# A change to a kernel

A Trainium2 kernel in Tile for eight cores. Each change is traced through the code before it is run; then its result is given, and at the end why.

## The inputs

From the reference program:

~~~python
D_MODEL = 2048
BATCH = 1
SEQ = 256
DEPTH = 1
N_META = 16
BLOCK = 128
PAD = BLOCK - N_META
ATT_WIDTH = D_MODEL // 2
ATT_HEAD_DIM = 64
ATT_Q_HEADS = ATT_WIDTH // ATT_HEAD_DIM
ATT_KV_HEADS = 2
ATT_GROUP = ATT_Q_HEADS // ATT_KV_HEADS
ATT_KV_WIDTH = ATT_KV_HEADS * ATT_HEAD_DIM
WINDOW = 128
ROPE_THETA = 10000.0
RET_WIDTH = D_MODEL - ATT_WIDTH
RET_HEAD_DIM = 256
RET_HEADS = RET_WIDTH // RET_HEAD_DIM
MIX_WIDTH = ATT_WIDTH + RET_WIDTH
SPLITS = [ATT_WIDTH,
          ATT_WIDTH + ATT_KV_WIDTH,
          ATT_WIDTH + 2 * ATT_KV_WIDTH,
          ATT_WIDTH + 2 * ATT_KV_WIDTH + RET_WIDTH,
          ATT_WIDTH + 2 * ATT_KV_WIDTH + 2 * RET_WIDTH,
          ATT_WIDTH + 2 * ATT_KV_WIDTH + 3 * RET_WIDTH]
IN_COLS = ATT_WIDTH + 2 * ATT_KV_WIDTH + 4 * RET_WIDTH
PEER_HEADS = 8
PEER_N_KEYS = 128
PEER_N_EXPERTS = PEER_N_KEYS * PEER_N_KEYS
PEER_D_KEY = 256
PEER_HALF = PEER_D_KEY // 2
PEER_TOPK = 16
PEER_TOKEN_BLOCK = 128
LN_EPS = 1e-5
def setup_float32(seed: int = 0) -> dict:
    key = jax.random.key(0)
    ks = jax.random.split(key, 16)
    nrm = lambda k, shape: jax.random.normal(k, shape, jnp.float32)
    x = nrm(ks[0], (BATCH, SEQ, D_MODEL))
    meta_tokens = nrm(ks[1], (N_META, D_MODEL))
    ln_in_g = 1.0 + 0.02 * nrm(ks[2], (D_MODEL,))
    ln_in_b = 0.02 * nrm(ks[3], (D_MODEL,))
    beta = DEEPNORM_BETA
    col_scale = jnp.concatenate([
        jnp.ones((ATT_WIDTH + ATT_KV_WIDTH,), jnp.float32),
        jnp.full((ATT_KV_WIDTH,), beta, jnp.float32),
        jnp.ones((2 * RET_WIDTH,), jnp.float32),
        jnp.full((RET_WIDTH,), beta, jnp.float32),
        jnp.ones((RET_WIDTH,), jnp.float32)])
    w_in = nrm(ks[4], (DEPTH, D_MODEL, IN_COLS)) * (D_MODEL ** -0.5) * col_scale
    att_sinks = 0.5 * nrm(ks[5], (DEPTH, ATT_Q_HEADS))
    w_out = nrm(ks[6], (DEPTH, MIX_WIDTH, D_MODEL)) * (MIX_WIDTH ** -0.5) * beta
    ln_mix_g = 1.0 + 0.02 * nrm(ks[7], (DEPTH, D_MODEL))
    ln_mix_b = 0.02 * nrm(ks[8], (DEPTH, D_MODEL))
    peer_wq = nrm(ks[9], (DEPTH, D_MODEL, PEER_HEADS * PEER_D_KEY)) * (D_MODEL ** -0.5)
    peer_subkeys = nrm(ks[10], (DEPTH, PEER_HEADS, 2, PEER_N_KEYS, PEER_HALF)) * (PEER_HALF ** -0.5)
    peer_u = nrm(ks[11], (DEPTH, PEER_N_EXPERTS, D_MODEL)) * (D_MODEL ** -0.5)
    peer_v = nrm(ks[12], (DEPTH, PEER_N_EXPERTS, D_MODEL)) * beta
    ln_ffn_g = 1.0 + 0.02 * nrm(ks[13], (DEPTH, D_MODEL))
    ln_ffn_b = 0.02 * nrm(ks[14], (DEPTH, D_MODEL))
    return {"x": x, "meta_tokens": meta_tokens, "ln_in_g": ln_in_g, "ln_in_b": ln_in_b,
            "w_in": w_in, "att_sinks": att_sinks, "w_out": w_out,
            "ln_mix_g": ln_mix_g, "ln_mix_b": ln_mix_b,
            "peer_wq": peer_wq, "peer_subkeys": peer_subkeys, "peer_u": peer_u, "peer_v": peer_v,
            "ln_ffn_g": ln_ffn_g, "ln_ffn_b": ln_ffn_b}
def setup_float32(seed=0):
    import zlib
    import numpy as np
    out = dict(_drawn_inputs(seed))
    spreads = {}
    factors = {'att_sinks': 8.0, 'ln_ffn_g': 2.779, 'ln_ffn_b': 2.788}
    for name, (base, spread) in spreads.items():
        noise = np.random.default_rng([zlib.crc32(name.encode()), seed]).standard_normal(out[name].shape)
        drawn = base * np.exp(spread * noise) if base else spread * noise
        out[name] = __import__('jax').numpy.asarray(drawn.astype(out[name].dtype))
    for name, factor in factors.items():
        out[name] = (out[name] * factor).astype(out[name].dtype)
    return out
def setup_inputs():
    return {k: jnp.asarray(v).astype(jnp.bfloat16) for k, v in setup_float32(0).items()}
~~~

## The kernel

This version passes the check below. Lines that stand in the diff are not repeated here, as marked.

~~~python
import ml_dtypes
import numpy as np
import concourse.bass as bass
import concourse.tile as tile
from concourse import mybir
BF = mybir.dt.bfloat16
F32 = mybir.dt.float32
U32 = mybir.dt.uint32
A = mybir.AluOpType
AF = mybir.ActivationFunctionType
AX = mybir.AxisListType
GROUPS = [list(range(8))]
ALL = ("core_a", "core_b", "hbm")
ALPHA = 2.0 ** 0.25
EPS = 1e-5
def input_shard_spec():
    return {
        "att_sinks": (None, ALL),
        "peer_wq": (None, None, ALL),
        "peer_subkeys": (None, ALL, None, None, None),
        "peer_u": (None, ALL, None),
        "peer_v": (None, ALL, None),
    }
def _tables():
    bf = ml_dtypes.bfloat16
    ident = np.eye(128, dtype=np.float32)
    sel = np.zeros((128, 8, 128), np.float32)
    for j in range(2):
        for q in range(4):
            for r in range(8):
                for i in range(16):
                    sel[r * 16 + i, j * 4 + q, q * 32 + j * 16 + i] = 1.0
    perm = np.zeros((128, 128), np.float32)
    for h in range(2):
        for d in range(32):
            perm[64 * h + d + 32, 64 * h + d] = -1.0
            perm[64 * h + d, 64 * h + d + 32] = 1.0
    quarter = np.zeros((128, 128), np.float32)
    for q in range(4):
        quarter[q, 32 * q:32 * q + 32] = 1.0
    q = np.arange(128)
    mask = np.full((128, 400), -1e30, np.float32)
    qp, kp = q[:, None] + 16, np.arange(144)[None, :]
    d = qp - kp
    mask[:, :144][(d >= 0) & (d < 128)] = 0.0
# ... lines 46 to 52 stand in the diff
        return (inv[rows][:, None] * pos[None, :]).astype(np.float32)
    aa = angles(64, np.arange(128) % 32)
    ar = angles(256, np.arange(128))
    blk = np.zeros((128, 128), np.float32)
    for p in range(128):
        blk[p, p % 32::32] = 0.25
    cf = np.concatenate([np.cos(aa), np.sin(aa), np.cos(ar), np.sin(ar), blk], 1).astype(np.float32)
    dec = np.zeros((4, 128, 640), np.float32)
    for h in range(4):
        g = 1.0 - 2.0 ** (-5.0 - h)
        for col, (k0, kn, q0, qn) in zip((0, 256, 512), ((0, 16, 16, 256), (16, 128, 16, 256), (144, 128, 144, 128))):
            rel = (q0 + np.arange(qn))[None, :] - (k0 + np.arange(kn))[:, None]
            dec[h, :kn, col:col + qn] = np.where(rel >= 0, np.exp(np.maximum(rel, 0) * np.log(g)), 0.0) / 16.0
    pc = np.zeros((8, 128, 4), np.float32)
    for c in range(8):
        pc[c, :, 0] = 16.0 * c
# ... lines 69 to 78 stand in the diff
    pc_d = nc.inline_tensor(pc_np, name="ccore")
    x = ins["x"][0]
    w_in, w_out, wq = ins["w_in"][0], ins["w_out"][0], ins["peer_wq"][0]
    sk = ins["peer_subkeys"][0, 0]
    u, v = ins["peer_u"][0], ins["peer_v"][0]
    out = outs[0][0]
    dma = nc.sync.dma_start
    def vec(k):
        return ins[k][0] if len(ins[k].shape) == 2 else ins[k][:]
    p0_cm = tc.sbuf_pool(name="p0", bufs=1)
    p0 = p0_cm.__enter__()
    stage_cm = tc.tile_pool(name="stage", bufs=4, side="right")
# ... lines 91 to 119 stand in the diff
    wrq = early.tile([128, 16, 256], BF, name="wrq")
# ... lines 121 to 154 stand in the diff
        rs = p0.tile([128, 1], F32, name=f"rs_{name}")
        nc.gpsimd.tensor_tensor(rs[:n, :], ve[:n, :], neghalf[:n, :], A.pow)
        return rs
    gbc = p0.tile([128, 2, 16], F32, name="gbc")
    hT = early.tile([128, 16, 272], BF, name="hT")
    def normalise(t, n, name):
        st = early.tile([128, 4, 6], F32, name=f"st_{name}")
        for k in range(4):
            nc.vector.bn_stats(st[:n, k, :], t[:, 512 * k:512 * k + 512])
        mv = early.tile([128, 2], F32, name=f"mv_{name}")
# ... lines 165 to 187 stand in the diff
        for c in range(16):
            nc.tensor.matmul(ps[:, :n], lhsT=w_ap(c), rhs=hT[:, c, c0:], start=c == 0, stop=c == 15)
        raw = early.tile([128, 272], BF, name=f"raw_{name}")
        nc.scalar.copy(raw[:, :n], ps[:, :n])
        rot = mm([128, 272])
        nc.tensor.matmul(rot[:, :n], lhsT=perm, rhs=raw[:, :n], start=True, stop=True)
        a = early.tile([128, 272], F32, name="ra", tag="ra")
        b = early.tile([128, 272], F32, name="rb", tag="rb")
        nc.vector.tensor_tensor(a[:, :n], ps[:, :n], cosa[:, c0:], A.mult)
        nc.vector.tensor_tensor(b[:, :n], rot[:, :n], sina[:, c0:], A.mult)
# ... lines 198 to 247 stand in the diff
        nc.tensor.matmul(sc[:, 0:144], lhsT=qT[hs, 0:128], rhs=kT[hs, 0:144], start=True, stop=True)
        nc.tensor.matmul(sc[:, 144:400], lhsT=qT[hs, 128:256], rhs=kT[hs, 16:272], start=True, stop=True)
        ss = early.tile([128, 400], F32, name=f"ss{h}")
        nc.vector.scalar_tensor_tensor(ss[:], sc[:], 0.125, mask, A.mult, A.add)
        p = early.tile([128, 400], BF, name=f"p{h}")
        sm = early.tile([128, 12], F32, name=f"sm{h}")
        for j, (a, b) in enumerate(((0, 144), (144, 400))):
            nc.vector.reduce_max(sm[:, j:j + 1], ss[:, a:b], axis=AX.X)
        nc.vector.tensor_scalar(sm[:, 2:4], sm[:, 0:2], sinkf[:, h:h + 1], -1.0, A.max, A.mult)
        for j, (a, b) in enumerate(((0, 144), (144, 400))):
            nc.scalar.activation(p[:, a:b], ss[:, a:b], AF.Exp, bias=sm[:, 2 + j:3 + j], accum_out=sm[:, 4 + j:5 + j])
            nc.scalar.activation(sm[:, 6 + j:7 + j], sinkf[:, h:h + 1], AF.Exp, bias=sm[:, 2 + j:3 + j])
        nc.vector.tensor_tensor(sm[:, 8:10], sm[:, 4:6], sm[:, 6:8], A.add)
# ... lines 261 to 266 stand in the diff
            nc.tensor.transpose(pt[:, 1 + k, :], p[:, 16 + 128 * k:144 + 128 * k], ident)
# ... lines 268 to 287 stand in the diff
        if j:
            pieces.append((vn[2][:, 0:256], at[:, 512:640]))
        for k, (vv, aa) in enumerate(pieces):
            nc.tensor.matmul(ps[:], lhsT=aa, rhs=vv, start=k == 0, stop=k == len(pieces) - 1)
        st = early.tile([128, 6], F32, name=f"gst{j}")
        mv = early.tile([128, 2], F32, name=f"gmv{j}")
        nc.vector.bn_stats(st[:], ps[:])
        nc.vector.bn_aggr(mv[:], st[:])
        rs = rsqrt_eps(mv[:, 1:2], 128, f"gn{j}")
# ... lines 297 to 334 stand in the diff
                inc = cc.remote_dma_broadcast_einops(recv[j][:], part[j][:], remote_sem=sem, rearrange="R (S p) f -> S (R p) f")
                cc.wait_inc(sem, inc, acquire=[recv[j][:]])
    def fold(recv):
        ps = mm([128, 512])
        for j in range(2):
# ... lines 340 to 370 stand in the diff
    h1t = [late.tile([128, 16, 32], BF, name=f"h1t{k}", tag=f"ht{k}") for k in range(2)]
    h1g = [late.tile([128, 8, 16, 32], BF, name=f"h1g{k}", tag="h1hi" if k == 0 else "aT") for k in range(2)]
    for k in range(2):
# ... lines 374 to 414 stand in the diff
        nc.tensor.transpose(ps[:, k, :], skr[:, k, :], ident)
    nc.vector.tensor_copy(skT[:], ps[:])
    qh = late.tile([128, 2, 256], BF, name="qh", tag="ht0")
    ql = late.tile([128, 2, 256], BF, name="ql", tag="ht1")
    qps = [mm([128, 256]) for _ in range(2)]
# ... lines 420 to 426 stand in the diff
    iota16 = late.tile([128, 16], F32, name="iota16")
    nc.gpsimd.iota(iota16[:], pattern=[[1, 16]], base=0, channel_multiplier=0, allow_small_or_imprecise_dtypes=True)
    iota_i2 = late.tile([128, 128, 16], BF, name="iota_i2")
    nc.gpsimd.iota(iota_i2[:], pattern=[[1, 128], [0, 16]], base=0, channel_multiplier=0, allow_small_or_imprecise_dtypes=True)
    iota_m = p0.tile([128, 16, 128], BF, name="iota_m", tag="part0")
    nc.gpsimd.iota(iota_m[:], pattern=[[1, 16], [0, 128]], base=0, channel_multiplier=0, allow_small_or_imprecise_dtypes=True)
    routes = []
    for j in range(2):
        js = slice(128 * j, 128 * j + 128)
        sps = mm([128, 2, 128])
        for p in range(2):
            for k, qq in enumerate((qh, ql)):
                nc.tensor.matmul(sps[:, p, :], lhsT=qq[:, p, js], rhs=skT[:, p, :], start=k == 0, stop=k == 1)
        s0 = late.tile([128, 2, 128], F32, name="s0", tag="s0")
        nc.vector.tensor_copy(s0[:], sps[:])
        s1 = late.tile([128, 2, 128], F32, name="s1", tag="scr")
        tv = late.tile([128, 2, 16], F32, name="tv", tag="tv")
        ti = late.tile([128, 2, 16], U32, name="ti", tag="ti")
        for p in range(2):
            nc.vector.max(tv[:, p, 0:8], s0[:, p, :])
            nc.vector.match_replace(s1[:, p, :], tv[:, p, 0:8], s0[:, p, :], -3.0e38)
            nc.vector.max(tv[:, p, 8:16], s1[:, p, :])
            nc.vector.max_index(ti[:, p, 0:8], tv[:, p, 0:8], s0[:, p, :])
            nc.vector.max_index(ti[:, p, 8:16], tv[:, p, 8:16], s1[:, p, :])
        tif = late.tile([128, 2, 16], F32, name="tif", tag="tif")
        nc.vector.tensor_copy(tif[:], ti[:])
        cand = late.tile([128, 16, 16], F32, name="cand", tag="cand")
        nc.vector.tensor_tensor(cand[:], tv[:, 0, :].unsqueeze(2).to_broadcast([128, 16, 16]), tv[:, 1, :].unsqueeze(1).to_broadcast([128, 16, 16]), A.add)
        cf2 = cand[:].rearrange("p a b -> p (a b)")
        cand1 = late.tile([128, 256], F32, name="cand1", tag="scr")
        fv = late.tile([128, 16], F32, name="fv", tag="fv")
        fi = late.tile([128, 16], U32, name="fi", tag="fi")
# ... lines 459 to 464 stand in the diff
        nc.vector.tensor_single_scalar(ab[:, 0, :], fi[:], 4, A.logical_shift_right)
        nc.vector.tensor_single_scalar(ab[:, 1, :], fi[:], 15, A.bitwise_and)
        abf = late.tile([128, 2, 16], F32, name="abf", tag="abf")
        nc.vector.tensor_copy(abf[:], ab[:])
        pkt = late.tile([128, 3, 16], BF, name="pkt", tag="pkt")
        idf = late.tile([128, 2, 16], F32, name="idf", tag="idf")
        for p in range(2):
            oh = late.tile([128, 16, 16], F32, name="oh", tag="scr")
            nc.vector.tensor_tensor(oh[:], abf[:, p, :].unsqueeze(2).to_broadcast([128, 16, 16]), iota16[:].unsqueeze(1).to_broadcast([128, 16, 16]), A.is_equal)
# ... lines 474 to 483 stand in the diff
        for k in range(3):
            nc.tensor.transpose(tp[:, k, :], pkt[:, k, :], ident)
        rsend = late.tile([16, 384], BF, name=f"rsend{j}")
        nc.vector.tensor_copy(rsend[:], tp[:].rearrange("p a b -> p (a b)"))
        rt = late.tile([128, 384], BF, name=f"rt_{j}")
        with tc.collective(replica_groups=GROUPS, shared_outs=[rt[:]], sems=1) as cc:
            (sem,) = cc.sems
            inc = cc.remote_dma_broadcast_einops(rt[:], rsend[:], remote_sem=sem, repeat="R p f -> S (R p) f")
# ... lines 492 to 534 stand in the diff
        inc = cc.remote_dma_broadcast_einops(every[:], yb[:], remote_sem=sem, repeat="R p f -> S p R f")
# ... lines 536 to 540 stand in the diff
~~~

## The check

Each version is built for the chip and then run in the instruction-level simulator with its race detector on. The run must end, and the outputs must be finite and agree with the reference within bounds. A version can fail by a data race, a semaphore race, a deadlock, NaN or inf, wrong values, a read of memory that it has not written, or a refusal by the build. The simulator fills memory that was never written with NaN and refuses most reads of bytes that still belong to an earlier tile. Tile gives a tile its slot at its first write; tiles of one tag take their slots in the order in which the code first writes them, while other ready work may be reordered; a deadlock over slots is found when the kernel is built.

## Change 1, to the kernel above

~~~diff
--- before.py
+++ after.py
@@ -46,7 +46,7 @@
     qp, kp = q[:, None] + 144, np.arange(256)[None, :] + 16
     d = qp - kp
     mask[:, 144:][(d >= 0) & (d < 128)] = 0.0
-    cb = np.concatenate([ident, sel.reshape(128, 1024), perm, quarter, mask], 1).astype(bf)
+    cb = np.concatenate([perm, quarter, mask, sel.reshape(128, 1024)], 1).astype(bf)
     pos = np.arange(272, dtype=np.float32)
     def angles(dh, rows):
         inv = (10000.0 ** (-np.arange(0, dh, 2, dtype=np.float32) / np.float32(dh))).astype(np.float32)
@@ -69,10 +69,11 @@
         pc[c, :, 1] = 1.0 - c % 2
         pc[c, :, 2] = c % 2
         pc[c, :, 3] = -0.5
-    return cb, cf, dec, pc
+    return ident.astype(bf), cb, cf, dec, pc
 def kernel(tc, ins, outs):
     nc = tc.nc
-    cb_np, cf_np, dec_np, pc_np = _tables()
+    id_np, cb_np, cf_np, dec_np, pc_np = _tables()
+    id_d = nc.inline_tensor(id_np, name="cid")
     cb_d = nc.inline_tensor(cb_np, name="cbf")
     cf_d = nc.inline_tensor(cf_np, name="cfp")
     dec_d = nc.inline_tensor(dec_np, name="cdec")
@@ -91,29 +92,41 @@
     stage = stage_cm.__enter__()
     tr_cm = tc.psum_pool(name="ptr", bufs=2)
     ptr = tr_cm.__enter__()
-    mm_cm = tc.psum_pool(name="pmm", bufs=6)
+    mm_cm = tc.psum_pool(name="pmm", bufs=4)
     pmm = mm_cm.__enter__()
+    putr_cm = tc.psum_pool(name="putr", bufs=2)
+    putr = putr_cm.__enter__()
     early_cm = tc.sbuf_pool(name="early", bufs=1)
     early = early_cm.__enter__()
     def mm(shape, dtype=F32):
         return pmm.tile(shape, dtype, name="mm", tag="mm")
-    def tr(shape):
-        return ptr.tile(shape, BF, name="tr", tag="tr")
-    xt = [p0.tile([128, 2048], BF, name=f"x{k}", tag=f"ut{15 - k}") for k in range(2)]
-    xm = p0.tile([16, 2048], BF, name="xm", tag="ut13")
-    dma(out=xt[0][:], in_=x[0:128, :])
-    cb = p0.tile([128, cb_np.shape[1]], BF, name="cb")
-    dma(out=cb[:], in_=cb_d[:, :])
+    def tr(shape, dtype=BF):
+        return ptr.tile(shape, dtype, name="tr", tag="tr")
+    def wide(name, tag):
+        return p0.tile([128, 2048], BF, name=name, tag=tag)
+    pid = nc.sync.partition_id()
+    hd, kv = pid // 2, pid // 4
+    wr = w_in.rearrange("(c p) n -> p c n", p=128)
+    order = tc.manual_schedule(engines={mybir.EngineType.SP})
+    order.__enter__()
+    xt = [wide(f"x{k}", f"recv{k}") for k in range(2)]
+    xm = p0.tile([16, 2048], BF, name="xm", tag="wqB")
+    for h in range(2):
+        dma(out=xt[0][:, 1024 * h:1024 * h + 1024], in_=x[0:128, 1024 * h:1024 * h + 1024])
+    dma(out=xm[:], in_=ins["meta_tokens"][:, :])
+    ident_t = p0.tile([128, 128], BF, name="ident")
+    dma(out=ident_t[:], in_=id_d[:, :])
+    for h in range(2):
+        dma(out=xt[1][:, 1024 * h:1024 * h + 1024], in_=x[128:256, 1024 * h:1024 * h + 1024])
     gbrow = p0.tile([16, 2, 128], BF, name="gbrow")
     dma(out=gbrow[:, 0, :], in_=ins["ln_in_g"].rearrange("(c p) -> c p", p=128))
     dma(out=gbrow[:, 1, :], in_=ins["ln_in_b"].rearrange("(c p) -> c p", p=128))
-    dma(out=xt[1][:], in_=x[128:256, :])
-    dma(out=xm[:], in_=ins["meta_tokens"][:, :])
-    ident, perm, quarter, mask = cb[:, 0:128], cb[:, 1152:1280], cb[:, 1280:1408], cb[:, 1408:1808]
-    sel = cb[:, 128:1152].rearrange("p (a b) -> p a b", a=8)
-    pid = nc.sync.partition_id()
-    hd, kv = pid // 2, pid // 4
-    wr = w_in.rearrange("(c p) n -> p c n", p=128)
+    un = []
+    def load_u(m):
+        t = stage.tile([128, 2048], BF, name="un")
+        dma(out=t[:], in_=u[128 * m:128 * m + 128, :])
+        un.append(t)
+    load_u(0)
     wak = early.tile([128, 16, 64], BF, name="wak")
     waq = early.tile([128, 16, 128], BF, name="waq")
     wrk = early.tile([128, 16, 256], BF, name="wrk")
@@ -121,34 +134,49 @@
     wnat = early.tile([128, 16, 448], BF, name="wnat")
     dma(out=wak[:], in_=wr[:, :, bass.ds(kv * 64 + 1024, 64)])
     dma(out=waq[:], in_=wr[:, :, bass.ds(pid * 128, 128)])
+    load_u(1)
+    cb = p0.tile([128, cb_np.shape[1]], BF, name="cb")
+    dma(out=cb[:, 0:656], in_=cb_d[:, 0:656])
     cf = p0.tile([128, cf_np.shape[1]], F32, name="cf")
     dma(out=cf[:], in_=cf_d[:, :])
+    dma(out=wrk[:], in_=wr[:, :, bass.ds(hd * 256 + 2304, 256)])
     pc = p0.tile([128, 4], F32, name="pc")
     dma(out=pc[:], in_=pc_d[bass.ds(pid, 1), :, :].rearrange("a p f -> (a p) f"))
-    dma(out=wrk[:], in_=wr[:, :, bass.ds(hd * 256 + 2304, 256)])
+    sink = p0.tile([128, 2], BF, name="sink")
+    dma(out=sink[:], in_=ins["att_sinks"][:, :].to_broadcast([128, 2]))
     dma(out=wrq[:], in_=wr[:, :, bass.ds(hd * 256 + 1280, 256)])
-    dec = early.tile([128, 640], F32, name="dec")
-    dma(out=dec[:], in_=dec_d[bass.ds(hd, 1), :, :].rearrange("a p f -> (a p) f"))
+    load_u(2)
     dma(out=wnat[:, :, 256:320], in_=wr[:, :, bass.ds(kv * 64 + 1152, 64)])
     dma(out=wnat[:, :, 0:256], in_=wr[:, :, bass.ds(hd * 256 + 3328, 256)])
     dma(out=wnat[:, :, 320:448], in_=wr[:, :, bass.ds(pid * 128 + 4352, 128)])
-    sink = p0.tile([128, 2], BF, name="sink")
-    dma(out=sink[:], in_=ins["att_sinks"][:, :].to_broadcast([128, 2]))
+    dec = early.tile([128, 640], F32, name="dec")
+    dma(out=dec[:], in_=dec_d[bass.ds(hd, 1), :, :].rearrange("a p f -> (a p) f"))
+    load_u(3)
+    wo = [early.tile([128, 2048], BF, name=f"wo{k}") for k in range(2)]
+    dma(out=wo[0][:], in_=w_out[bass.ds(pid * 128, 128), :])
+    dma(out=wo[1][:], in_=w_out[bass.ds(pid * 128 + 1024, 128), :])
+    dma(out=cb[:, 656:1680], in_=cb_d[:, 656:1680])
     xo = early.tile([128, 512], BF, name="xo")
     for q in range(4):
         dma(out=xo[32 * q:32 * q + 32, :], in_=x[bass.ds(pid * 32, 32), 512 * q:512 * q + 512])
-    gv = early.tile([4, 6, 512], BF, name="gv")
+    gv = [p0.tile([4, 3, 512], BF, name=f"gv{k}", tag=f"part{k}") for k in range(2)]
     for n, k in enumerate(("ln_in_g", "ln_in_b", "ln_mix_g", "ln_mix_b", "ln_ffn_g", "ln_ffn_b")):
-        dma(out=gv[:, n, :], in_=vec(k).rearrange("(q f) -> q f", q=4))
-    wo = [p0.tile([128, 2048], BF, name=f"wo{k}", tag=f"ut{11 + k}") for k in range(2)]
-    dma(out=wo[0][:], in_=w_out[bass.ds(pid * 128, 128), :])
-    dma(out=wo[1][:], in_=w_out[bass.ds(pid * 128 + 1024, 128), :])
+        dma(out=gv[n // 3][:, n % 3, :], in_=vec(k).rearrange("(q f) -> q f", q=4))
     skr = p0.tile([128, 2, 128], BF, name="skr")
     dma(out=skr[:], in_=sk.rearrange("a n c -> n a c"))
+    wq_r = wq.rearrange("(c p) n -> p c n", p=128)
+    wqs = [p0.tile([128, 8, 256], BF, name=f"wqs{k}", tag=f"wq{'AB'[k]}") for k in range(2)]
+    for k in range(2):
+        dma(out=wqs[k][:], in_=wq_r[:, 8 * k:8 * k + 8, :])
+    ident = ident_t[:]
+    perm, quarter, mask = cb[:, 0:128], cb[:, 128:256], cb[:, 256:656]
+    sel = cb[:, 656:1680].rearrange("p (a b) -> p a b", a=8)
     cosa, sina, cosr, sinr = (cf[:, 272 * k:272 * k + 272] for k in range(4))
     blk = cf[:, 1088:1216]
     neghalf = p0.tile([128, 1], F32, name="neghalf")
     nc.vector.memset(neghalf[:], -0.5)
+    ebase = p0.tile([128, 16], F32, name="ebase")
+    nc.vector.memset(ebase[:], float(np.exp(np.float64(1.0))))
     def rsqrt_eps(var_ap, n, name):
         ve = p0.tile([128, 1], F32, name=f"ve_{name}")
         nc.vector.tensor_scalar(ve[:n, :], var_ap, EPS, None, A.add)
@@ -165,23 +193,55 @@
         nc.vector.bn_aggr(mv[:n, :], st[:n, :, :])
         rs = rsqrt_eps(mv[:n, 1:2], n, name)
         nc.vector.tensor_scalar(t[:], t[:], mv[:n, 0:1], rs[:n, :], A.subtract, A.mult)
+    def normalise_act(t, n, name):
+        junk = p0.tile([16, 2048], BF, name="junk", tag="gb")
+        mv = early.tile([128, 8], F32, name=f"mv_{name}")
+        nc.scalar.activation(junk[:n, :], t[:], AF.Square, accum_out=mv[:n, 0:1])
+        nc.scalar.activation(junk[:n, :], t[:], AF.Identity, accum_out=mv[:n, 1:2])
+        nc.gpsimd.tensor_scalar(mv[:n, 2:4], mv[:n, 0:2], 1.0 / 2048, None, A.mult)
+        nc.gpsimd.tensor_tensor(mv[:n, 4:5], mv[:n, 3:4], mv[:n, 3:4], A.mult)
+        nc.gpsimd.tensor_tensor(mv[:n, 5:6], mv[:n, 2:3], mv[:n, 4:5], A.subtract)
+        nc.gpsimd.tensor_scalar(mv[:n, 5:6], mv[:n, 5:6], EPS, None, A.add)
+        nc.gpsimd.tensor_tensor(mv[:n, 6:7], mv[:n, 5:6], neghalf[:n, :], A.pow)
+        nc.gpsimd.tensor_tensor(mv[:n, 7:8], mv[:n, 3:4], mv[:n, 6:7], A.mult)
+        nc.gpsimd.tensor_scalar(mv[:n, 7:8], mv[:n, 7:8], -1.0, None, A.mult)
+        nc.scalar.activation(t[:], t[:], AF.Identity, bias=mv[:n, 7:8], scale=mv[:n, 6:7])
+    uT = []
+    evac = [0]
+    def transpose_u(m):
+        ut = p0.tile([128, 16, 128], BF, name="ut", tag=f"ut{m}")
+        uT.append(ut)
+        for b in range(2):
+            ps = putr.tile([128, 8, 128], BF, name="ups")
+            for c in range(8):
+                s = 1024 * b + 128 * c
+                nc.tensor.transpose(ps[:, c, :], un[m][:, s:s + 128], ident)
+            if evac[0] % 3 == 2:
+                nc.vector.tensor_copy(ut[:, 8 * b:8 * b + 8, :], ps[:])
+            else:
+                nc.scalar.copy(ut[:, 8 * b:8 * b + 8, :], ps[:])
+            evac[0] += 1
+        if m + 4 < 16:
+            load_u(m + 4)
     normalise(xt[0], 128, "x0")
-    g_ps = tr([128, 2, 16])
+    normalise_act(xm, 16, "xm")
+    normalise(xt[1], 128, "x1")
+    hps = [mm([128, 3, 272], BF) for _ in range(4)] + [tr([128, 3, 272]), tr([128, 1, 272])]
+    for c in range(16):
+        nc.tensor.transpose(hps[c // 3][:, c % 3, 16:144], xt[0][:, 128 * c:128 * c + 128], ident)
+    for c in range(16):
+        nc.tensor.transpose(hps[c // 3][:, c % 3, 0:16], xm[:, 128 * c:128 * c + 128], ident[:16, :16])
+    g_ps = putr.tile([128, 2, 16], BF, name="ups")
     for k in range(2):
         nc.tensor.transpose(g_ps[:, k, :], gbrow[:, k, :], ident[:16, :16])
     nc.vector.tensor_copy(gbc[:], g_ps[:])
-    normalise(xm, 16, "xm")
-    normalise(xt[1], 128, "x1")
     for c in range(16):
-        ps = tr([128, 272])
-        s = slice(128 * c, 128 * c + 128)
-        nc.tensor.transpose(ps[:, 0:16], xm[:, s], ident[:16, :16])
-        nc.tensor.transpose(ps[:, 16:144], xt[0][:, s], ident)
-        nc.tensor.transpose(ps[:, 144:272], xt[1][:, s], ident)
+        nc.tensor.transpose(hps[c // 3][:, c % 3, 144:272], xt[1][:, 128 * c:128 * c + 128], ident)
+        ps = hps[c // 3][:, c % 3, :]
         if c % 2:
-            nc.scalar.activation(hT[:, c, :], ps[:], AF.Identity, bias=gbc[:, 1, c:c + 1], scale=gbc[:, 0, c:c + 1])
+            nc.scalar.activation(hT[:, c, :], ps, AF.Identity, bias=gbc[:, 1, c:c + 1], scale=gbc[:, 0, c:c + 1])
         else:
-            nc.vector.tensor_scalar(hT[:, c, :], ps[:], gbc[:, 0, c:c + 1], gbc[:, 1, c:c + 1], A.mult, A.add)
+            nc.vector.tensor_scalar(hT[:, c, :], ps, gbc[:, 0, c:c + 1], gbc[:, 1, c:c + 1], A.mult, A.add)
     def rope_att(w_ap, c0, name):
         n = 272 - c0
         ps = mm([128, 272])
@@ -198,50 +258,15 @@
         r = early.tile([128, 272], BF, name=f"rope_{name}")
         nc.vector.tensor_tensor(r[:, :n], a[:, :n], b[:, :n], A.add)
         return r
-    ak2 = p0.tile([128, 16, 128], BF, name="ak2", tag="ut10")
+    ak2 = p0.tile([128, 16, 128], BF, name="ak2", tag="wqA")
     for k in range(2):
         nc.gpsimd.tensor_copy(ak2[:, :, 64 * k:64 * k + 64], wak[:])
+    transpose_u(0)
     kT = rope_att(lambda c: ak2[:, c, :], 0, "k")
     qT = rope_att(lambda c: waq[:, c, :], 16, "q")
-    def rope_ret(w, c0, name):
-        n = 272 - c0
-        p1, p2 = mm([128, 272]), mm([128, 272])
-        for e, ps in enumerate((p1, p2)):
-            for c in range(16):
-                nc.tensor.matmul(ps[:, :n], lhsT=w[:, c, 128 * e:128 * e + 128], rhs=hT[:, c, c0:], start=c == 0, stop=c == 15)
-        t = [early.tile([128, 272], F32, name=f"rt{k}", tag=f"rt{k}") for k in range(4)]
-        nc.vector.tensor_tensor(t[0][:, :n], p1[:, :n], cosr[:, c0:], A.mult)
-        nc.vector.tensor_tensor(t[1][:, :n], p2[:, :n], sinr[:, c0:], A.mult)
-        nc.vector.tensor_tensor(t[2][:, :n], p2[:, :n], cosr[:, c0:], A.mult)
-        nc.vector.tensor_tensor(t[3][:, :n], p1[:, :n], sinr[:, c0:], A.mult)
-        r = early.tile([128, 2, 272], BF, name=f"rret_{name}")
-        nc.vector.tensor_tensor(r[:, 0, :n], t[0][:, :n], t[1][:, :n], A.subtract)
-        nc.vector.tensor_tensor(r[:, 1, :n], t[2][:, :n], t[3][:, :n], A.add)
-        return r
-    rk = rope_ret(wrk, 0, "k")
-    rq = rope_ret(wrq, 16, "q")
-    spans = ((0, 16), (16, 128), (144, 128))
-    vn = []
-    gate = []
-    for k, (t0, n) in enumerate(spans):
-        ps = mm([128, 448])
-        cols = 320 if k == 0 else 448
-        for c in range(16):
-            nc.tensor.matmul(ps[:n, :cols], lhsT=hT[:, c, t0:t0 + n], rhs=wnat[:, c, :cols], start=c == 0, stop=c == 15)
-        vt = early.tile([128, 320], BF, name=f"vn{k}")
-        nc.scalar.copy(vt[:n, :], ps[:n, 0:320])
-        vn.append(vt)
-        if k:
-            th = early.tile([128, 128], F32, name=f"th{k}")
-            nc.scalar.activation(th[:], ps[:, 320:448], AF.Tanh, scale=0.5)
-            nc.vector.tensor_scalar(th[:], th[:], 0.5, 0.5, A.mult, A.add)
-            gt = early.tile([128, 128], F32, name=f"gt{k}")
-            nc.vector.tensor_tensor(gt[:], ps[:, 320:448], th[:], A.mult)
-            gate.append(gt)
     sinkf = p0.tile([128, 2], F32, name="sinkf")
     nc.vector.tensor_copy(sinkf[:], sink[:])
-    mixT = early.tile([128, 2, 256], BF, name="mixT")
-    o_att = mm([128, 256])
+    probs = []
     for h in range(2):
         hs = slice(64 * h, 64 * h + 64)
         sc = mm([128, 400])
@@ -261,6 +286,59 @@
         nc.vector.reciprocal(sm[:, 10:12], sm[:, 8:10])
         for j, (a, b) in enumerate(((0, 144), (144, 400))):
             nc.vector.tensor_scalar(p[:, a:b], p[:, a:b], sm[:, 10 + j:11 + j], None, A.mult)
+        probs.append(p)
+    def rope_ret(w, c0, name):
+        n = 272 - c0
+        p1, p2 = mm([128, 272]), mm([128, 272])
+        for e, ps in enumerate((p1, p2)):
+            for c in range(16):
+                nc.tensor.matmul(ps[:, :n], lhsT=w[:, c, 128 * e:128 * e + 128], rhs=hT[:, c, c0:], start=c == 0, stop=c == 15)
+        t = [early.tile([128, 272], F32, name=f"rt{k}", tag=f"rt{k}") for k in range(4)]
+        nc.vector.tensor_tensor(t[0][:, :n], p1[:, :n], cosr[:, c0:], A.mult)
+        nc.vector.tensor_tensor(t[3][:, :n], p1[:, :n], sinr[:, c0:], A.mult)
+        nc.vector.tensor_tensor(t[1][:, :n], p2[:, :n], sinr[:, c0:], A.mult)
+        nc.vector.tensor_tensor(t[2][:, :n], p2[:, :n], cosr[:, c0:], A.mult)
+        r = early.tile([128, 2, 272], BF, name=f"rret_{name}")
+        nc.vector.tensor_tensor(r[:, 0, :n], t[0][:, :n], t[1][:, :n], A.subtract)
+        nc.vector.tensor_tensor(r[:, 1, :n], t[2][:, :n], t[3][:, :n], A.add)
+        return r
+    rk = rope_ret(wrk, 0, "k")
+    transpose_u(1)
+    rq = rope_ret(wrq, 16, "q")
+    spans = ((0, 16), (16, 128), (144, 128))
+    at = early.tile([128, 640], BF, name="at")
+    for (t0, n), (c0, q0, qn) in zip(spans, ((0, 0, 256), (256, 0, 256), (512, 128, 128))):
+        ps = mm([128, 256])
+        for e in range(2):
+            nc.tensor.matmul(ps[:n, :qn], lhsT=rk[:, e, t0:t0 + n], rhs=rq[:, e, q0:q0 + qn], start=e == 0, stop=e == 1)
+        nc.vector.tensor_tensor(at[:n, c0:c0 + qn], ps[:n, :qn], dec[:n, c0:c0 + qn], A.mult)
+    transpose_u(2)
+    vn = []
+    gate = [None]
+    for k, (t0, n) in enumerate(spans):
+        ps = mm([128, 448])
+        cols = 320 if k == 0 else 448
+        for c in range(16):
+            nc.tensor.matmul(ps[:n, :cols], lhsT=hT[:, c, t0:t0 + n], rhs=wnat[:, c, :cols], start=c == 0, stop=c == 15)
+        vt = early.tile([128, 320], BF, name=f"vn{k}")
+        nc.scalar.copy(vt[:n, :], ps[:n, 0:320])
+        vn.append(vt)
+        if k:
+            th = early.tile([128, 128], F32, name=f"th{k}")
+            nc.scalar.activation(th[:], ps[:, 320:448], AF.Tanh, scale=0.5)
+            nc.vector.tensor_scalar(th[:], th[:], 0.5, 0.5, A.mult, A.add)
+            gt = early.tile([128, 128], F32, name=f"gt{k}")
+            nc.vector.tensor_tensor(gt[:], ps[:, 320:448], th[:], A.mult)
+            gate.append(gt)
+    transpose_u(3)
+    transpose_u(4)
+    mixT = early.tile([128, 2, 2, 8, 16], BF, name="mixT")
+    def by_tile(ap):
+        return ap.rearrange("p (s j i) -> p j s i", s=8, j=2)
+    o_att = mm([128, 256])
+    for h in range(2):
+        hs = slice(64 * h, 64 * h + 64)
+        p = probs[h]
         pt = tr([128, 4, 128])
         nc.tensor.transpose(pt[:16, 0, :], p[:, 0:16], ident)
         for k in range(3):
@@ -268,20 +346,16 @@
         ptm = early.tile([16, 128], BF, name=f"ptm{h}")
         pts = early.tile([128, 3, 128], BF, name=f"pts{h}")
         nc.vector.tensor_copy(ptm[:], pt[:16, 0, :])
-        nc.scalar.copy(pts[:], pt[:, 1:4, :])
+        nc.vector.tensor_copy(pts[:], pt[:, 1:4, :])
         vs = slice(256, 320)
         nc.tensor.matmul(o_att[hs, 0:128], lhsT=vn[0][:16, vs], rhs=ptm[:], start=True, stop=False)
         nc.tensor.matmul(o_att[hs, 0:128], lhsT=vn[1][:, vs], rhs=pts[:, 0, :], start=False, stop=True)
         nc.tensor.matmul(o_att[hs, 128:256], lhsT=vn[1][:, vs], rhs=pts[:, 1, :], start=True, stop=False)
         nc.tensor.matmul(o_att[hs, 128:256], lhsT=vn[2][:, vs], rhs=pts[:, 2, :], start=False, stop=True)
-    nc.vector.tensor_copy(mixT[:, 0, :], o_att[:])
-    at = early.tile([128, 640], BF, name="at")
-    for (t0, n), (c0, q0, qn) in zip(spans, ((0, 0, 256), (256, 0, 256), (512, 128, 128))):
-        ps = mm([128, 256])
-        for e in range(2):
-            nc.tensor.matmul(ps[:n, :qn], lhsT=rk[:, e, t0:t0 + n], rhs=rq[:, e, q0:q0 + qn], start=e == 0, stop=e == 1)
-        nc.vector.tensor_tensor(at[:n, c0:c0 + qn], ps[:n, :qn], dec[:n, c0:c0 + qn], A.mult)
-    rT = tr([128, 2, 128])
+    nc.vector.tensor_copy(mixT[:, 0, :, :, :], by_tile(o_att[:]))
+    transpose_u(5)
+    transpose_u(6)
+    rT = tr([128, 256])
     for j in range(2):
         ps = mm([128, 256])
         pieces = [(vn[0][:16, 0:256], at[:16, 128 * j:128 * j + 128]), (vn[1][:, 0:256], at[:, 256 + 128 * j:384 + 128 * j])]
@@ -297,38 +371,34 @@
         o1 = early.tile([128, 128], F32, name=f"o1_{j}")
         nc.vector.tensor_scalar(o1[:], ps[:, 0:128], pc[:, 1:2], None, A.mult)
         nc.vector.scalar_tensor_tensor(o1[:], ps[:, 128:256], pc[:, 2:3], o1[:], A.mult, A.add)
-        nc.vector.tensor_scalar(o1[:], o1[:], mv[:, 0:1], rs[:], A.subtract, A.mult)
+        nc.vector.scalar_tensor_tensor(o1[:], o1[:], mv[:, 0:1], gate[1 + j][:], A.subtract, A.mult)
         ob = early.tile([128, 128], BF, name=f"ob_{j}")
-        nc.vector.tensor_tensor(ob[:], o1[:], gate[j][:], A.mult)
-        nc.tensor.transpose(rT[:, j, :], ob[:], ident)
-    nc.vector.tensor_copy(mixT[:, 1, :], rT[:].rearrange("p a b -> p (a b)"))
-    h_own = early.tile([128, 512], F32, name="h_own")
-    gb = p0.tile([128, 6, 512], BF, name="gb")
-    for n in range(6):
-        ps = mm([128, 512])
-        nc.tensor.matmul(ps[:], lhsT=quarter[:4, :], rhs=gv[:, n, :], start=True, stop=True)
-        nc.scalar.copy(gb[:, n, :], ps[:])
-    def ln_own(src, dst, n, name):
+        nc.vector.tensor_scalar(ob[:], o1[:], rs[:], None, A.mult)
+        nc.tensor.transpose(rT[:, 128 * j:128 * j + 128], ob[:], ident)
+    nc.vector.tensor_copy(mixT[:, 1, :, :, :], by_tile(rT[:]))
+    gb = p0.tile([128, 6, 512], BF, name="gb", tag="gb")
+    def load_gb(rows):
+        for n in rows:
+            ps = mm([128, 512])
+            nc.tensor.matmul(ps[:], lhsT=quarter[:4, :], rhs=gv[n // 3][:, n % 3, :], start=True, stop=True)
+            nc.scalar.copy(gb[:, n, :], ps[:])
+    def ln_own(src, tmp, dst, n, name):
         st = p0.tile([128, 6], F32, name=f"ost_{name}")
-        mv = p0.tile([128, 4], F32, name=f"omv_{name}")
+        mv = p0.tile([128, 2], F32, name=f"omv_{name}")
         nc.vector.bn_stats(st[:], src[:])
-        nc.vector.bn_aggr(mv[:, 0:2], st[:])
-        nc.vector.tensor_tensor(mv[:, 2:3], mv[:, 0:1], mv[:, 0:1], A.mult)
-        nc.vector.tensor_tensor(mv[:, 1:2], mv[:, 1:2], mv[:, 2:3], A.add)
+        nc.vector.bn_aggr(mv[:], st[:])
+        nc.vector.scalar_tensor_tensor(mv[:, 1:2], mv[:, 0:1], mv[:, 0:1], mv[:, 1:2], A.mult, A.add)
         ps = mm([128, 2])
-        nc.tensor.matmul(ps[:], lhsT=blk, rhs=mv[:, 0:2], start=True, stop=True)
+        nc.tensor.matmul(ps[:], lhsT=blk, rhs=mv[:], start=True, stop=True)
         m2 = p0.tile([128, 4], F32, name=f"om2_{name}")
         nc.vector.tensor_copy(m2[:, 0:2], ps[:])
-        nc.vector.tensor_tensor(m2[:, 2:3], m2[:, 0:1], m2[:, 0:1], A.mult)
-        nc.vector.tensor_tensor(m2[:, 3:4], m2[:, 1:2], m2[:, 2:3], A.subtract)
-        rs = rsqrt_eps(m2[:, 3:4], 128, f"o{name}")
-        nc.vector.tensor_scalar(dst[:], src[:], m2[:, 0:1], rs[:], A.subtract, A.mult)
-        nc.vector.tensor_tensor(dst[:], dst[:], gb[:, n, :], A.mult)
-        nc.vector.tensor_tensor(dst[:], dst[:], gb[:, n + 1, :], A.add)
-    ln_own(xo, h_own, 0, "in")
-    def token_cols(ap, j):
-        return ap.rearrange("p (s j i) -> p j s i", s=8, j=2)[:, j, :, :]
-    def exchange_add(part, recv, name):
+        nc.vector.scalar_tensor_tensor(m2[:, 2:3], m2[:, 0:1], m2[:, 0:1], m2[:, 1:2], A.mult, A.subtract)
+        nc.vector.tensor_scalar(m2[:, 3:4], m2[:, 2:3], -1.0, EPS, A.mult, A.add)
+        rs = p0.tile([128, 1], F32, name=f"ors_{name}")
+        nc.gpsimd.tensor_tensor(rs[:], m2[:, 3:4], neghalf[:], A.pow)
+        nc.vector.scalar_tensor_tensor(tmp[:], src[:], m2[:, 0:1], gb[:, n, :], A.subtract, A.mult)
+        nc.vector.scalar_tensor_tensor(dst[:], tmp[:], rs[:], gb[:, n + 1, :], A.mult, A.add)
+    def exchange_add(part, recv):
         for j in range(2):
             with tc.collective(replica_groups=GROUPS, shared_outs=[recv[j][:]], sems=1) as cc:
                 (sem,) = cc.sems
@@ -340,31 +410,30 @@
             for q in range(4):
                 nc.tensor.matmul(ps[:], lhsT=sel[:, 4 * j + q, :], rhs=recv[j][:, 512 * q:512 * q + 512], start=j + q == 0, stop=j * 4 + q == 7)
         return ps
-    def wide(name, j):
-        return p0.tile([128, 2048], BF, name=f"{name}{j}", tag=f"{name}{j}")
-    part = [wide("part", j) for j in range(2)]
-    recv = [wide("recv", j) for j in range(2)]
-    mixP = early.tile([128, 2, 2, 128], BF, name="mixP")
-    for k in range(2):
-        for j in range(2):
-            nc.vector.tensor_copy(mixP[:, k, j, :].rearrange("p (s i) -> p s i", s=8), token_cols(mixT[:, k, :], j))
+    h_own = early.tile([128, 512], F32, name="h_own")
+    part = [wide(f"mp{j}", f"part{j}") for j in range(2)]
+    recv = [wide(f"mr{j}", f"recv{j}") for j in range(2)]
+    load_gb(range(6))
+    ln_own(xo, h_own, h_own, 0, "in")
     for j in range(2):
         for d in range(4):
             ps = mm([128, 512])
             for k in range(2):
-                nc.tensor.matmul(ps[:], lhsT=mixP[:, k, j, :], rhs=wo[k][:, 512 * d:512 * d + 512], start=k == 0, stop=k == 1)
+                nc.tensor.matmul(ps[:], lhsT=mixT[:, k, j, :, :].rearrange("p s i -> p (s i)"), rhs=wo[k][:, 512 * d:512 * d + 512], start=k == 0, stop=k == 1)
             if d % 2:
                 nc.vector.tensor_copy(part[j][:, 512 * d:512 * d + 512], ps[:])
             else:
                 nc.scalar.copy(part[j][:, 512 * d:512 * d + 512], ps[:])
-    exchange_add(part, recv, "mix")
+    for m in range(7, 10):
+        transpose_u(m)
+    exchange_add(part, recv)
     pre = p0.tile([128, 512], F32, name="pre")
     nc.vector.scalar_tensor_tensor(pre[:], h_own[:], ALPHA, fold(recv)[:], A.mult, A.add)
     early_cm.__exit__(None, None, None)
     late_cm = tc.tile_pool(name="late", bufs=1, reuse_waits="tile")
     late = late_cm.__enter__()
     h1 = p0.tile([128, 512], F32, name="h1")
-    ln_own(pre, h1, 2, "mix")
+    ln_own(pre, pre, h1, 2, "mix")
     h1b = [late.tile([128, 512], BF, name=f"h1b{k}") for k in range(2)]
     nc.vector.tensor_copy(h1b[0][:], h1[:])
     nc.vector.tensor_tensor(h1b[1][:], h1[:], h1b[0][:], A.subtract)
@@ -374,41 +443,18 @@
         ps = tr([128, 4, 128])
         for f in range(4):
             nc.tensor.transpose(ps[:, f, :], h1b[k][:, 128 * f:128 * f + 128], ident)
-        for f in range(4):
-            nc.vector.tensor_copy(h1t[k][:].rearrange("p (q f) t -> p f q t", f=4)[:, f, :, :], ps[:, f, :].rearrange("p (q t) -> p q t", q=4))
+        nc.vector.tensor_copy(h1t[k][:].rearrange("p (q f) t -> p f q t", f=4), ps[:].rearrange("p f (q t) -> p f q t", q=4))
         with tc.collective(replica_groups=GROUPS, shared_outs=[h1g[k][:]], sems=1) as cc:
             (sem,) = cc.sems
             inc = cc.remote_dma_broadcast_einops(h1g[k][:].rearrange("p r c t -> p r (c t)"), h1t[k][:].rearrange("p c t -> p (c t)"), remote_sem=sem, repeat="R p f -> S p R f")
             cc.wait_inc(sem, inc, acquire=[h1g[k][:]])
     def h1m(k, c):
         return h1g[k][:, :, c, :].rearrange("p r (j i) -> p j r i", j=2)
-    wqs = p0.tile([128, 16, 256], BF, name="wqs", tag="wqA")
-    dma(out=wqs[:], in_=wq.rearrange("(c p) n -> p c n", p=128))
-    uT = []
-    ev = 0
-    for m in range(16):
-        ut = p0.tile([128, 16, 128], BF, name="ut", tag=f"ut{m}")
-        uT.append(ut)
-        un = stage.tile([128, 2048], BF, name="un")
-        dma(out=un[:], in_=u[128 * m:128 * m + 128, :])
-        for b in range(2):
-            ps = tr([128, 8, 128])
-            for c in range(8):
-                s = 1024 * b + 128 * c
-                nc.tensor.transpose(ps[:, c, :], un[:, s:s + 128], ident)
-            if ev % 5 in (1, 3):
-                nc.scalar.copy(ut[:, 8 * b:8 * b + 8, :], ps[:])
-            else:
-                nc.vector.tensor_copy(ut[:, 8 * b:8 * b + 8, :], ps[:])
-            ev += 1
+    for m in range(10, 16):
+        transpose_u(m)
     stage_cm.__exit__(None, None, None)
     stage2_cm = tc.tile_pool(name="stage2", bufs=1, side="right", reuse_waits="tile")
     stage2 = stage2_cm.__enter__()
-    vt = []
-    for m in range(16):
-        t = (late if m < 12 else stage2).tile([128, 2048], BF, name=f"v{m}")
-        dma(out=t[:], in_=v[128 * m:128 * m + 128, :])
-        vt.append(t)
     skT = late.tile([128, 2, 128], BF, name="skT")
     ps = tr([128, 2, 128])
     for k in range(2):
@@ -420,7 +466,7 @@
     for k in range(2):
         for p in range(2):
             for c in range(16):
-                nc.tensor.matmul(qps[p][:], lhsT=wqs[:, c, 128 * p:128 * p + 128], rhs=h1m(k, c), start=k + c == 0, stop=k == 1 and c == 15)
+                nc.tensor.matmul(qps[p][:], lhsT=wqs[c // 8][:, c % 8, 128 * p:128 * p + 128], rhs=h1m(k, c), start=k + c == 0, stop=k == 1 and c == 15)
     for p in range(2):
         nc.scalar.copy(qh[:, p, :], qps[p][:])
         nc.vector.tensor_tensor(ql[:, p, :], qps[p][:], qh[:, p, :], A.subtract)
@@ -459,6 +505,10 @@
         nc.vector.max(fv[:, 0:8], cf2)
         nc.vector.match_replace(cand1[:], fv[:, 0:8], cf2, -3.0e38)
         nc.vector.max(fv[:, 8:16], cand1[:])
+        sm = late.tile([128, 4], F32, name="rsm", tag="rsm")
+        ge = late.tile([128, 16], F32, name="ge", tag="ge")
+        nc.vector.tensor_scalar(ge[:], fv[:], fv[:, 0:1], None, A.subtract)
+        nc.gpsimd.tensor_tensor(ge[:], ebase[:], ge[:], A.pow)
         nc.vector.max_index(fi[:, 0:8], fv[:, 0:8], cf2)
         nc.vector.max_index(fi[:, 8:16], fv[:, 8:16], cand1[:])
         ab = late.tile([128, 2, 16], U32, name="ab", tag="ab")
@@ -474,10 +524,7 @@
             nc.vector.tensor_tensor(oh[:], oh[:], tif[:, p, :].unsqueeze(1).to_broadcast([128, 16, 16]), A.mult)
             nc.vector.reduce_sum(idf[:, p, :], oh[:], axis=AX.X)
         nc.vector.tensor_copy(pkt[:, 0:2, :], idf[:])
-        sm = late.tile([128, 4], F32, name="rsm", tag="rsm")
-        ge = late.tile([128, 16], F32, name="ge", tag="ge")
-        nc.vector.tensor_scalar(sm[:, 0:1], fv[:, 0:1], -1.0, None, A.mult)
-        nc.scalar.activation(ge[:], fv[:], AF.Exp, bias=sm[:, 0:1], accum_out=sm[:, 1:2])
+        nc.vector.reduce_sum(sm[:, 1:2], ge[:], axis=AX.X)
         nc.vector.reciprocal(sm[:, 2:3], sm[:, 1:2])
         nc.vector.tensor_scalar(pkt[:, 2, :], ge[:], sm[:, 2:3], None, A.mult)
         tp = tr([16, 3, 128])
@@ -492,43 +539,53 @@
             cc.wait_inc(sem, inc, acquire=[rt[:]])
         routes.append(rt)
     aT = late.tile([128, 16, 2, 128], BF, name="aT", tag="aT")
+    vt = []
+    for m in range(8):
+        t = (stage2 if m < 4 else late).tile([128, 2048], BF, name=f"v{m}")
+        dma(out=t[:], in_=v[128 * m:128 * m + 128, :])
+        vt.append(t)
     for m in range(16):
         ps = mm([128, 256])
         for c in range(16):
             nc.tensor.matmul(ps[:], lhsT=uT[m][:, c, :], rhs=h1m(0, c), start=c == 0, stop=c == 15)
         nc.scalar.activation(aT[:, m, :, :].rearrange("p a b -> p (a b)"), ps[:], AF.Gelu)
-    am = p0.tile([128, 2, 16, 128], BF, name="am", tag="wqA")
+        if m < 8:
+            t = p0.tile([128, 2048], BF, name=f"v{m + 8}", tag=f"ut{m}")
+            dma(out=t[:], in_=v[128 * (m + 8):128 * (m + 9), :])
+            vt.append(t)
+    am = late.tile([128, 2, 16, 128], BF, name="am")
     for j in range(2):
         rt = routes[j]
         i1l = late.tile([128, 128], BF, name=f"i1l{j}")
         nc.vector.tensor_scalar(i1l[:], rt[:, 0:128], pc[:, 0:1], None, A.subtract)
         nc.vector.tensor_tensor(am[:, j, :, :], i1l[:].unsqueeze(1).to_broadcast([128, 16, 128]), iota_m[:], A.is_equal)
         nc.vector.tensor_tensor(am[:, j, :, :], am[:, j, :, :], rt[:, 256:384].unsqueeze(1).to_broadcast([128, 16, 128]), A.mult)
-    for j in range(2):
-        rt = routes[j]
         for g in range(4):
-            gps = mm([128, 32, 16])
+            gps = tr([128, 32, 16], F32)
             for half in range(2):
                 t0 = 32 * g + 16 * half
-                bm = p0.tile([128, 128, 16], BF, name="bm", tag=f"recv{half}")
+                bm = late.tile([128, 128, 16], BF, name="bm", tag=f"bm{(2 * g + half) % 3}")
                 nc.vector.tensor_tensor(bm[:], rt[:, 128 + t0:144 + t0].unsqueeze(1).to_broadcast([128, 128, 16]), iota_i2[:], A.is_equal)
                 for t in range(16):
                     nc.tensor.matmul(gps[:, 16 * half + t, :], lhsT=bm[:, :, t], rhs=am[:, j, :, t0 + t], start=True, stop=True)
             w = aT[:, :, j, 32 * g:32 * g + 32]
             nc.vector.tensor_tensor(w, gps[:].rearrange("p t m -> p m t"), w, A.mult)
-        part[j] = wide("part", j)
+    part = [wide(f"fp{j}", f"part{j}") for j in range(2)]
+    for j in range(2):
         for d in range(4):
             ps = mm([128, 512])
             for m in range(16):
                 nc.tensor.matmul(ps[:], lhsT=aT[:, m, j, :], rhs=vt[m][:, 512 * d:512 * d + 512], start=m == 0, stop=m == 15)
-            nc.scalar.copy(part[j][:, 512 * d:512 * d + 512], ps[:])
-    recv = [wide("recv", j) for j in range(2)]
-    exchange_add(part, recv, "ffn")
+            if j and d == 3:
+                nc.scalar.copy(part[j][:, 512 * d:512 * d + 256], ps[:, 0:256])
+                nc.vector.tensor_copy(part[j][:, 512 * d + 256:512 * d + 512], ps[:, 256:512])
+            else:
+                nc.scalar.copy(part[j][:, 512 * d:512 * d + 512], ps[:])
+    recv = [wide(f"fr{j}", f"recv{j}") for j in range(2)]
+    exchange_add(part, recv)
     nc.vector.scalar_tensor_tensor(pre[:], h1[:], ALPHA, fold(recv)[:], A.mult, A.add)
-    y = pre
-    ln_own(pre, y, 4, "ffn")
     yb = late.tile([128, 512], BF, name="yb")
-    nc.vector.tensor_copy(yb[:], y[:])
+    ln_own(pre, pre, yb, 4, "ffn")
     every = late.tile([128, 8, 512], BF, name="every", tag="aT")
     with tc.collective(replica_groups=GROUPS, shared_outs=[every[:]], sems=1) as cc:
         (sem,) = cc.sems
@@ -536,5 +593,6 @@
         cc.wait_inc(sem, inc, acquire=[every[:]])
     for q in range(4):
         dma(out=out.rearrange("(r t) d -> t r d", r=8)[:, :, 512 * q:512 * q + 512], in_=every[32 * q:32 * q + 32, :, :])
-    for cm in (late_cm, mm_cm, tr_cm, stage2_cm, p0_cm):
+    order.__exit__(None, None, None)
+    for cm in (late_cm, putr_cm, mm_cm, tr_cm, stage2_cm, p0_cm):
         cm.__exit__(None, None, None)
~~~

### Trace

1. Diff, hunk by hunk.
- Constants: `ident` leaves `cb`. The new `cb` order is perm, quarter, mask, sel, with slices 0:128, 128:256, 256:656 and 656:1680.
- PSUM pools: `ptr` 2, `pmm` 6 to 4, new `putr` 2.
- Load block: `manual_schedule` covers SP. `xt` takes tags `recv0/1`, `xm` takes `wqB`, `gv` takes `part0/1`, `wo` moves to early, and `wqs[0]/[1]` take `wqA/wqB`. `load_u(0..3)` are placed among the loads.
- New `ebase`, `normalise_act` (junk on tag `gb`) and `transpose_u`.
- `hT` is built through `hps` (four mm tiles, two tr tiles).
- `ak2` moves from tag `ut10` to `wqA`. Scores move before `rope_ret`, and `at` before `vn`.
- `mixT` is five-dimensional, `mixP` goes, the gate index becomes `1 + j`, and `ln_own` is fused.
- `u` transposes are spread along the kernel, and qps reads `wqs[c // 8]`.
- Router exp becomes a GpSimd pow. `v8..15` take the `ut` tags, `am` goes to late, `bm` gets three tags, and `gps` goes to tr.
- Output: `ln_own` writes `yb`, and the exit list gains `putr_cm`.

2. Constants. `perm` is 128 wide, `quarter` 128, `mask` 400, `sel` 1024, so the edges are 128, 256, 656 and 1680. The two `cb` DMAs cover 0:656 and 656:1680, all columns. `ident = ident_t[:]` is filled by its own DMA. These agree.

3. PSUM count. 2 + 4 + 2 = 8 banks. `hps` tiles are 3*272*2 = 1632 bytes, `ups` is 8*128*2 = 2048, and `gps` in F32 is 32*16*4 = 2048. Each fits one bank. `hps` holds four mm and two tr slots, while `g_ps` uses `putr`, so nothing in the `hT` loop asks for a seventh slot. c = 15 uses `hps[5]`, index 0, of shape [128, 1, 272]; c = 14 uses `hps[4]`, index 2. In range.

4. Tags `recv0/1`. First writes in code order: `xt[k]` by DMA, `mr{k}` by the exchange, `fr{k}` by the second exchange. `xt` is last read by the `hT` transposes, well before the exchange. The order and the lifetimes agree.

5. Tags `part0/1`. Order: `gv[k]`, `mp{k}`, then `iota_m` (part0), then `fp{k}`. `load_gb(range(6))` reads `gv` before the `mp` copies, and `iota_m` is last read by the `am` comparison for j = 1, before the `fp` copies. Tag `gb`: `junk` is written and only then `gb`; junk has no later reader. These close.

6. Tag `wqB`. `xm` is written by `dma(out=xm[:], ...)`, then `wqs[1]` by `dma(out=wqs[k][:], ...)` with k = 1. On SP in program order the second DMA waits for the release of `xm`, whose last readers are the sixteen `ident[:16, :16]` transposes. Those need `xm`, `ident_t` and PSUM, with no DMA later than `wqs[1]`. SP stalls there but proceeds.

7. Tag `wqA`. Does the same hold? The first write in code order is `dma(out=wqs[k][:], in_=wq_r[:, 8 * k:8 * k + 8, :])` with k = 0, in the load block. The second is `nc.gpsimd.tensor_copy(ak2[:, :, 64 * k:64 * k + 64], wak[:])`, where `ak2 = p0.tile(..., tag="wqA")`. `p0` has `bufs=1`, so there is one slot. The order here is the reverse of `wqB`: the long-lived tile comes first and the short-lived one second.

8. When is `wqs[0]` released? Its readers are the matmuls `lhsT=wqs[c // 8][:, c % 8, ...]`, `rhs=h1m(k, c)`, for c = 0..7 at k = 0 and k = 1. `h1m` reads `h1g[k]`, which receives `h1t[k]`, from `h1b`, from `h1`, from `pre`, from `fold(recv)`, from `part[j]`, from the matmul on `mixT`, whose `mixT[:, 0, ...]` is `o_att`. `o_att` comes from `probs`, and these come from `sc`, a matmul of `qT` and `kT[hs, 0:144]`. `kT = rope_att(lambda c: ak2[:, c, :], 0, "k")` reads `ak2`.

9. So `ak2` needs the `wqA` slot, the slot is held by `wqs[0]` until its last matmul, and that matmul transitively needs `ak2`. The cycle is closed. Could `ak2` be written first instead? The slot is given at first write, in the order in which the code writes tiles of one tag, and the code writes `wqs[0]` first; besides, the SP order is fixed and nothing in it places that DMA behind `ak2`. In the kernel before the change `ak2` had `ut10`, and the next tile of that tag, `ut`, was written far later, after `kT`. This is a slot deadlock on every schedule.

10. Remaining places, `transpose_u`. `load_u(m + 4)` follows the transposes of `un[m]`; the stage pool has four slots, so load 4 waits on `un[0]`. Last: m = 11 loads 15. Calls are 0, 1, 2, 3 and 4, 5 and 6, 7 to 9, 10 to 15; each `un` exists before use.

11. Arithmetic. `normalise_act`: mv2 is the mean square, mv3 the mean, mv5 the variance plus EPS, mv6 the inverse root, mv7 minus mean times it; `neghalf` is written before. `ln_own`: mean² minus the mean square, times -1 plus EPS, gives the right term; (src-mean)*g*rs+b is the same expression. `gate = [None]` with index 1 + j gives the entries for k = 1 and 2. `by_tile` splits 256 = 8*2*16 as `token_cols` did. `ebase` to the power of a non-positive difference equals exp.

12. `v8..15` on `ut{m}`: each DMA stands after the sixteen matmuls that read `uT[m]`; `vt` is appended in order 0..7 then 8..15, since all of 0..7 are listed first. `aT` follows `h1g[1]` on tag `aT`, last read by qps. GpSimd touches no PSUM in the added lines. The early and late space totals are not formed here; no overflow is shown.

13. Weighing. The one fault found is the `wqA` cycle of steps 7 to 9, independent of schedule and met while slots are assigned. No race or wrong value could be reached before it. The forecast is that the build reports a deadlock over the slot shared by `wqs0` and `ak2`.

Verdict before the run: it deadlocks (chance of passing: 4 in 100).

### Result

The version deadlocked.

~~~text
concourse.bass_interp.DeadlockException: Deadlock detected!
Tile ak2_299 (needed by I-300, InstTensorCopy from kernel.py::263) is waiting for a slot of tag 'wqA' of pool 'p0' (bufs=1); all of that tag's slots are held by wqs0_179.
If the tiles on a line above must be live at the same time, raise bufs= for their tag or give some of them another tag.
Core 0, ins I-326, InstMatmult from kernel.py::249 deadlocked waiting for instruction I-300, InstTensorCopy from kernel.py::263 to complete in instruction I-326
Core 0, ins I-326, InstMatmult from kernel.py::249 deadlocked waiting for instruction I-301, InstTensorCopy from kernel.py::263 to complete in instruction I-326
Core 0, ins I-327, InstMatmult from kernel.py::249 deadlocked waiting for instruction I-326, InstMatmult from kernel.py::249 to start in instruction I-327
Core 0, ins I-328, InstMatmult from kernel.py::249 deadlocked waiting for instruction I-327, InstMatmult from kernel.py::249 to start in instruction I-328
Core 0, ins I-329, InstMatmult from kernel.py::249 deadlocked waiting for instruction I-301, InstTensorCopy from 
~~~

## Trying a fix

Steps 7 to 9 found this fault: `ak2_299`, needed by I-300, waits for tag 'wqA' (bufs=1), held by `wqs0_179`. The repair must give `ak2` a slot free before `kT`. Tag `ut10` fits exactly, leaves the load order alone, and is first needed by `transpose_u(10)`.

~~~diff
--- before.py
+++ after.py
@@ -259,5 +259,5 @@
         nc.vector.tensor_tensor(r[:, :n], a[:, :n], b[:, :n], A.add)
         return r
-    ak2 = p0.tile([128, 16, 128], BF, name="ak2", tag="wqA")
+    ak2 = p0.tile([128, 16, 128], BF, name="ak2", tag="ut10")
     for k in range(2):
         nc.gpsimd.tensor_copy(ak2[:, :, 64 * k:64 * k + 64], wak[:])
~~~

`wqs[0]` now has `wqA` alone. `ut10` is taken by `ak2`, then `ut` of m = 10, then `v10`; `ak2` is released by the `kT` matmuls, which need none of these. Both `ak2` and `ut` take 4096 bytes per partition, so no space is added. `wqB` closes already, because `xm` comes first. The remaining risk is a fault later in the large change that the deadlock hid. Chance of passing: 87 in 100.

The patched version passed the check.

The run confirms that with `ak2` on `ut10` the slot cycle is gone and that no second fault lay behind it in the check; the patched version was not run on a chip. The list of tiles for `ut10` given before the run is wrong in its last entry: `v{m + 8}` takes tag `ut{m}` for m below 8, so `v10` takes `ut2`, and `ut10` holds only `ak2` and then `ut` of m = 10. The patch cures the fault. It gives up one line of the change, the move of `ak2` off `ut10`, and keeps the early `wqs` loads. Writing `wqs[0]` after the `kT` matmuls in the code is another place to mend, at the price of a later prefetch.

## Why change 1 failed

The rule that decides the case stands under the check: a tile takes its slot at its first write, in code order within a tag. With `bufs=1`, the earlier tile's last reader may then not depend on the later tile. Before the change `ak2` had tag `ut10`, whose next tile, `ut`, was first written only in the later `u` loop, and `wqs` was alone on `wqA` until `am`.

On a chip. The build stops while the instructions are being ordered, so no program exists and nothing reaches a chip.

The trace in hindsight. The forecast was right, by the right cause, and steps 7 to 9 decided it. Step 6's finding for `wqB` fits the patched version, which keeps `xm` ahead of `wqs[1]` in the load block. The tag orders of steps 4 and 5 stand in it unchanged, and so do those of step 12, where `v8..15` take `ut0` to `ut7`; `ut10` gains an earlier tile, `ak2`. The trace named no second fault, and the run showed none. Step 12 left the space totals open; the patched version keeps these tiles and shapes and passed, so they fit.

To carry over. When a first write is moved in the code, or a tile is given another tag, list the tiles of each one-slot tag concerned by first write, and check that no use of an earlier tile depends, even through other tiles, on a later tile of the same tag.
